# Hybrid block with three gated attention branches and final RMS normalisation

A Trainium2 kernel in Tile, and a series of changes to it. Each change is traced through the code, then its result is given.

The kernel normalises `x`, transposes it into `hb` as high and low float32r parts, and projects it through `w_in` with three-matmul split products, partly by a seven-product Strassen scheme. Values, queries, keys and gates go to DRAM tiles (`vd`, `qd`, `sgd`, `gmd`), and the attention parts of branches b, c and a read `vd` and `qd` back and store their results in `yd`. The Tensor engine's order in that phase is the code's order, and `fill` places steps of the generator `filler`, which computes the remaining gate projections, between the attention steps. The last phase gates branches c and a, multiplies each branch by `w_up` and then by `w_o`, adds `x` and normalises. Tile supplies the semaphores from the accesses it traces, and a slot of a tag passes on only after every access to its earlier tile.

## The inputs

The reference program's inputs, by name, type and shape:

~~~text
x: float32 [1, 1024, 1024]
norm_gain: float32 [1, 1024]
w_in: float32 [1, 1024, 8456]
b_forget: float32 [1, 8]
lambda_q1: float32 [1, 64]
lambda_k1: float32 [1, 64]
lambda_q2: float32 [1, 64]
lambda_k2: float32 [1, 64]
subln_gain: float32 [1, 128]
sinks: float32 [1, 8]
w_up_a: float32 [1, 512, 1024]
w_up_b: float32 [1, 512, 1024]
w_up_c: float32 [1, 512, 1024]
w_o: float32 [1, 1024, 1024]
final_gain: float32 [1024]
~~~

## The kernel

This version passes the check below. Parts that the changes do not touch are left out, as marked.

~~~python
import math
from contextlib import ExitStack
import concourse.bass as bass
import concourse.tile as tile
from concourse import mybir
from concourse.masks import make_identity
from concourse._compat import with_exitstack
F32 = mybir.dt.float32
F32R = mybir.dt.float32r
AF = mybir.ActivationFunctionType
ALU = mybir.AluOpType
PSUM = bass.MemoryType.PSUM
DRAM = bass.MemoryType.DRAM
P = 128
S = 1024
D = 1024
NK = D // P
NB = S // P
NEG = -1.0e30
RMS_EPS = 1e-6
QA, KA, VA, GA = 0, 512, 1024, 1536
QB, KB, VB, GB = 2048, 2560, 2688, 2816
QC, KC, VC, FC, GC = 3328, 3840, 4352, 4864, 4872
GM = 5384
SCALE = 0.125
SLOPES_A = [2.0 ** (-2 * (h + 1)) for h in range(4)]
SLOPES_B = [2.0 ** (-(h + 1)) for h in range(8)]
LAM_INIT = 0.8 - 0.6 * math.exp(0.0)
NST, NW, NSF = 5, 4, 4
NE, NF, NQK = 6, 3, 16
BP, BS, BT, BY = 2, 2, 2, 2
LAG, AHEAD, TVLAG = 2, 3, 1
NROW = 8
DIRECT = [(0, d) for d in range(8)] + [(2, d) for d in (6, 7, 4, 5, 2, 3, 0, 1)]
NLAST, GPART, NY, NSUM = 6, 2, 5, 8.0
WO_AT = (("c", 3), ("c", 7), ("a", 1), ("a", 2))
WO2_AT = (("a", 4), ("a", 5), ("a", 6), ("a", 7))
WO_V = (2, 3, (0, 0), 1)
GATE_AT = {"b": (0, 1, 2, 3, 4, 4, 5, 5), "c": (1, 1, 2, 2, 3, 4, 5, 5)}
FILL_END, FILL_Z = 8, 1.5
FILL_0, FILL_B, FILL_C, FILL_A = 28, 0.8, 0.6, 0.75
@with_exitstack
def hybrid_block_kernel(ctx, tc, x, norm_gain, w_in, b_forget, lambda_q1, lambda_k1, lambda_q2, lambda_k2,
# ... lines 44 to 47 left out
    norm_gain = norm_gain[0]
    w_in = w_in[0].rearrange("(kt p) e -> p kt e", p=P)
    w_o = w_o[0]
    w_up = {"a": w_up_a[0], "b": w_up_b[0], "c": w_up_c[0]}
    const = ctx.enter_context(tc.tile_pool(name="const", bufs=1))
    hp_ = ctx.enter_context(tc.tile_pool(name="hp", bufs=1))
    wp = ctx.enter_context(tc.tile_pool(name="wp", bufs=NW))
    small = ctx.enter_context(tc.tile_pool(name="small", bufs=4))
    dram = ctx.enter_context(tc.tile_pool(name="dram", bufs=1, space=DRAM))
    vd = dram.tile([S, 9, 2 * P], F32, name="vd")
    qd = dram.tile([2, 21 * P, S], F32, name="qd")
    cd = dram.tile([8, S], F32, name="cd")
    yd = {b: dram.tile([512, S], F32, name=f"yd_{b}") for b in "abc"}
    gmd = dram.tile([3, NK, P, S], F32, name="gmd")
    sgd = dram.tile([3, 4, P, S], F32, name="sgd")
    ssd = dram.tile([4, S], F32, name="ssd")
    rd = dram.tile([32, P], F32, name="rd")
    ident = const.tile([P, P], F32, name="ident")
    make_identity(nc, ident)
    A = 0.5 ** (1 / 3)
    eps_t = const.tile([P, 1], F32, name="eps_t")
    nc.vector.memset(eps_t, RMS_EPS / (A * A))
    def neg_rstd(ss):
        s = small.tile([P, 1], F32, name="rx_s")
        nc.scalar.activation(s, ss, AF.Sqrt, bias=eps_t, scale=1.0 / (D * A * A))
        v = small.tile([P, 1], F32, name="rx_v")
        nc.vector.tensor_scalar(out=v, in0=ss, scalar1=1.0 / D, scalar2=RMS_EPS, op0=ALU.mult, op1=ALU.add)
        r = small.tile([P, 1], F32, name="rx_r")
        nc.vector.reciprocal(r, s)
        t = small.tile([P, 1], F32, name="rx_t")
        nc.vector.tensor_scalar(out=t, in0=r, scalar1=r, scalar2=v, op0=ALU.mult, op1=ALU.mult)
        nc.vector.scalar_tensor_tensor(t, t, -3.0 * A * A, r, ALU.add, ALU.mult)
        return t
    def split(src, hi, lo, act=False, eng=nc.gpsimd):
        if act:
            nc.scalar.copy(hi, src)
        else:
            nc.gpsimd.tensor_scalar(out=hi, in0=src, scalar1=1.0, scalar2=1.0, op0=ALU.mult, op1=ALU.mult)
        eng.tensor_tensor(lo, src, hi.bitcast(F32), ALU.subtract)
    def mm3(ps, w, r, start=True, stop=True, n=4):
        for k in range(n):
            nc.tensor.matmul(ps, w[0][:, k, :], r[0][:, k, :], start=start and k == 0, stop=False)
            nc.tensor.matmul(ps, w[0][:, k, :], r[1][:, k, :], start=False, stop=False)
            nc.tensor.matmul(ps, w[1][:, k, :], r[0][:, k, :], start=False, stop=stop and k == n - 1)
    hb = {}
    for i in range(2):
        for j in range(2):
            hb[i, j] = [hp_.tile([P, 4, 512], F32R, name=f"h{i}{j}{t}", tag="h", bufs=8) for t in "hl"]
    sink_bc = const.tile([P, 8], F32, name="sink_bc")
    nsink = const.tile([P, 8], F32, name="nsink")
    bf_bc = const.tile([P, 8], F32, name="bf_bc")
    nlam = const.tile([P, 1], F32, name="nlam")
    qscale_b = const.tile([P, 4], F32, name="qscale_b")
    for h in range(8):
        nc.vector.memset(qscale_b[64 * (h % 2):64 * (h % 2) + 64, h // 2:h // 2 + 1], SCALE / SLOPES_B[h])
    lf = const.tile([P, NB, 8], F32, name="lf")
    ugains = const.tile([P, 1], F32, name="ugains")
    dens = const.tile([P, 32], F32, name="dens")
    ones = const.tile([P, 2], F32R, name="ones")
    nc.vector.memset(ones.bitcast(F32), 1.0)
    nc.scalar.activation(nlam, ones[:, 0:1].bitcast(F32), AF.Sqrt)
    def load_st(src):
        st = wp.tile([P, 4, P], F32, name="w_st", bufs=NST)
        nc.sync.dma_start(st, src)
        return st
    def load_half(col0, i):
        return load_st(w_in[:, 4 * i:4 * i + 4, col0:col0 + P])
    def operand(st, act=False):
        wh = wp.tile([P, 4, P], F32R, name="w_hi", bufs=NW)
        wl = wp.tile([P, 4, P], F32R, name="w_lo", bufs=NW)
        split(st, wh, wl, act)
        return wh, wl
    def direct_tile(col0, psum, act=False):
        w = [operand(load_half(col0, i), act) for i in range(2)]
        for c in range(2):
            ps = psum()
            mm3(ps, w[0], hb[0, c], stop=False)
            mm3(ps, w[1], hb[1, c], start=False)
            yield c, ps
    def strassen(a1, a2, b, psum, s_tile, u_tile, plus=None, act=True):
        (a11, a12), (a21, a22) = a1, a2
        def comb(x, y, op):
            t = s_tile()
            nc.vector.tensor_tensor(t, x, y, op)
            return t
        x = psum()
        mm3(x, operand(a11, act), b[0, 0])
        p1 = u_tile()
        nc.scalar.copy(p1, x)
        s1 = comb(a21, a22, ALU.add)
        s2 = comb(s1, a11, ALU.subtract)
        s3 = comb(a11, a21, ALU.subtract)
        s4 = comb(a12, s2, ALU.subtract)
        o12 = operand(a12, act)
        y = psum()
        mm3(y, operand(s2, act), b[2])
        u2 = u_tile()
        nc.vector.tensor_tensor(u2, y, p1, ALU.add)
        x2 = psum()
        mm3(x2, o12, b[1, 0])
        nc.vector.tensor_tensor(p1, x2, p1, ALU.add)
        yield 0, 0, p1
        z = psum()
        mm3(z, operand(s3, act), b[3])
        u3 = u_tile()
        nc.vector.tensor_tensor(u3, z, u2, ALU.add)
        v = psum()
        mm3(v, operand(s1, act), b[1])
        c22 = u_tile()
        nc.vector.tensor_tensor(c22, v, u3, ALU.add)
        yield 1, 1, c22
        nc.vector.tensor_tensor(u2, v, u2, ALU.add)
        v2 = psum()
        mm3(v2, operand(s4, act), b[1, 1])
        nc.vector.tensor_tensor(u2, v2, u2, ALU.add)
        yield 0, 1, u2
        q = psum()
        mm3(q, operand(a22, act), b[4])
        if plus is not None:
            nc.vector.tensor_tensor(u3, u3, plus, ALU.add)
        nc.vector.tensor_tensor(u3, u3, q, ALU.subtract)
        yield 1, 0, u3
    v_cols = ([(VB, 128), (FC, 8), (VC, 256)], [(VC + 256, 256), (VA, 128)], [(VA + 128, 384)])
    with tc.tile_pool(name="blk", bufs=8) as blk, \
            tc.tile_pool(name="ps_t", bufs=3, space=PSUM) as ps_t, \
            tc.tile_pool(name="ps_m", bufs=5, space=PSUM) as ps_m:
        def psum1():
            return ps_m.tile([P, 512], F32, name="pm")
        with tc.tile_pool(name="xp", bufs=2) as xp:
            def load_x(sb):
                xt = xp.tile([P, D], F32, name="xt", bufs=2)
                nc.sync.dma_start(xt, x[sb * P:(sb + 1) * P, :])
                return xt
            def prep(sb, xt):
                hr = xp.tile([P, D], F32, name="hr", bufs=3)
                ss = small.tile([P, 1], F32, name="ss")
                nc.scalar.activation(hr, xt, AF.Square, accum_out=ss)
                rstd = neg_rstd(ss)
                j, o = divmod(sb, 4)
                for i in range(2):
                    cols = slice(i * 512, i * 512 + 512)
                    nc.vector.scalar_tensor_tensor(hr[:, cols], xt[:, cols], rstd, gain[:, cols], ALU.mult, ALU.mult)
                    pt = ps_t.tile([P, 4, P], F32, name="pt")
                    for k in range(4):
                        nc.tensor.transpose(pt[:, k, :], hr[:, (4 * i + k) * P:(4 * i + k + 1) * P], ident)
                    hs = hb[i, j][0][:, :, o * P:(o + 1) * P]
                    ls = hb[i, j][1][:, :, o * P:(o + 1) * P]
# ... lines 195 to 197 left out
            def t_part(o, ms):
                sl = slice(o * P, o * P + P)
                def tmp():
                    return xp.tile([P, 4, P], F32, name="ts", tag="ts", bufs=6)
                def whole(pair, eng):
                    r = tmp()
                    eng.tensor_tensor(r, pair[0][:, :, sl].bitcast(F32), pair[1][:, :, sl].bitcast(F32), ALU.add)
                    return r
                def diff(a, b, eng):
                    r = tmp()
                    eng.tensor_tensor(r, a, b, ALU.subtract)
                    return r
                def put(m, r, eng):
                    hi, lo = (t[:, :, sl] for t in tb[m])
                    nc.scalar.copy(hi, r)
                    eng.tensor_tensor(lo, r, hi.bitcast(F32), ALU.subtract)
                v, g = nc.vector, nc.gpsimd
                r12 = whole(hb[0, 1], v)
                if 2 in ms:
# ... lines 217 to 219 left out
                    put(2, diff(r22, t1, v), g)
                else:
                    put(1, diff(r12, whole(hb[0, 0], g), v), g)
                    put(4, diff(whole(tb[2], v), whole(hb[1, 0], g), v), v)
            def load_vw(ch):
                parts = v_cols[ch]
                n = sum(c for _, c in parts)
                w = []
                for i in range(2):
                    wh = blk.tile([P, 4, n], F32R, name=f"vw_h{ch}{i}", tag="blk", padded_shape=[P, 4, 512])
                    wl = blk.tile([P, 4, n], F32R, name=f"vw_l{ch}{i}", tag="blk", padded_shape=[P, 4, 512])
                    for k in range(4):
                        ws = wp.tile([P, n], F32, name=f"vw_s{ch}", tag="w_st", bufs=NST, padded_shape=[P, 512])
                        o = 0
                        for c0, cn in parts:
                            nc.sync.dma_start(ws[:, o:o + cn], w_in[:, 4 * i + k, c0:c0 + cn])
                            o += cn
                        split(ws, wh[:, k, :], wl[:, k, :], True)
                    w.append((wh, wl))
                return w, n
            def v_block(ch, w, n, sb):
                j, o = divmod(sb, 4)
                pv = psum1()
                for i in range(2):
                    for k in range(4):
                        a_hi, a_lo = (hb[i, j][t][:, k, o * P:(o + 1) * P] for t in range(2))
                        f, l = i == 0 and k == 0, i == 1 and k == 3
                        nc.tensor.matmul(pv[:, :n], a_hi, w[i][0][:, k, :], start=f, stop=False)
                        nc.tensor.matmul(pv[:, :n], a_hi, w[i][1][:, k, :], start=False, stop=False)
                        nc.tensor.matmul(pv[:, :n], a_lo, w[i][0][:, k, :], start=False, stop=l)
                vt = xp.tile([P, 3, 2 * P], F32R, name="vt")
                for a, u0, nu, wd in (((0, 0, 1, 64), (136, 1, 2, 64)), ((0, 0, 2, 64), (256, 2, 1, 128)),
                                      ((0, 0, 3, 128),))[ch]:
                    src = pv[:, a:a + P * nu].rearrange("p (g e) -> p g e", e=wd)
                    dst = vt[:, u0:u0 + nu, :].rearrange("p u (g t e) -> p (u g) t e", t=2, e=wd)
                    nc.scalar.copy(dst[:, :, 0, :], src)
                    nc.vector.tensor_tensor(dst[:, :, 1, :], src, dst[:, :, 0, :].bitcast(F32), ALU.subtract)
                if ch == 0:
                    nc.vector.tensor_tensor(lf[:, sb, :], pv[:, 128:136], bf_bc, ALU.add)
                nc.sync.dma_start(vd[sb * P:(sb + 1) * P, 3 * ch:3 * ch + 3, :], vt.bitcast(F32))
            def late_consts():
                nc.sync.dma_start(sink_bc, sinks[0].partition_broadcast(P))
                nc.vector.tensor_scalar_mul(nsink, sink_bc, -1.0)
                nc.sync.dma_start(bf_bc, b_forget[0].partition_broadcast(P))
                nc.sync.dma_start(ugains, subln_gain[0].unsqueeze(1))
                nc.vector.tensor_scalar_mul(ugains, ugains, 1.0 - LAM_INIT)
            def forget():
                lf2 = lf.rearrange("p a b -> p (a b)")
                az = xp.tile([P, 64], F32, name="az", bufs=1)
                nc.vector.scalar_tensor_tensor(az, lf2, -1.0, lf2, ALU.mult, ALU.min)
                ez = xp.tile([P, 64], F32, name="ez", bufs=1)
                nc.scalar.activation(ez, az, AF.Exp)
                u = xp.tile([P, 64], F32, name="u1", bufs=1)
                nc.vector.tensor_scalar_add(u, ez, 1.0)
                lu = xp.tile([P, 64], F32, name="lu", bufs=1)
                nc.scalar.activation(lu, u, AF.Ln)
                nc.vector.tensor_scalar_add(u, u, -1.0)
                zr = xp.tile([P, 64], F32, name="zr", bufs=1)
                nc.vector.tensor_scalar(out=zr, in0=u, scalar1=0.0, scalar2=1.0, op0=ALU.is_equal, op1=ALU.mult)
                nc.vector.tensor_tensor(u, u, zr, ALU.add)
                nc.vector.reciprocal(az, u)
                nc.vector.tensor_tensor(lu, lu, az, ALU.mult)
                nc.vector.tensor_tensor(lu, lu, zr, ALU.add)
                nc.vector.tensor_tensor(lu, lu, ez, ALU.mult)
                nc.vector.scalar_tensor_tensor(lf2, lf2, 0.0, lu, ALU.min, ALU.subtract)
                lfT, cT = (xp.tile([P, S], F32, name=f"fg{t}", tag="hr", bufs=3)[:8, :] for t in range(2))
                for half in range(2):
                    pt = ps_t.tile([P, 4, P], F32, name="ptc", tag="pt")
# ... lines 288 to 290 left out
                nc.vector.tensor_tensor_scan(out=cT, data0=lfT, data1=lfT, initial=0.0, op0=ALU.add, op1=ALU.min)
                nc.sync.dma_start(cd, cT)
            def lambdas():
                lam = xp.tile([P, 6, 64], F32, name="lam", tag="hr", bufs=3, padded_shape=[P, 16, 64])
                lam_t, lam_e = lam[:, 4, :2], lam[:, 5, :2]
                for j, v in enumerate((lambda_q1, lambda_k1, lambda_q2, lambda_k2)):
                    nc.sync.dma_start(lam[:, j, :], v[0].partition_broadcast(P))
                for j in range(2):
                    nc.vector.tensor_tensor_reduce(out=lam[:, 2 * j, :], in0=lam[:, 2 * j, :], in1=lam[:, 2 * j + 1, :],
                                                   op0=ALU.mult, op1=ALU.add, scale=1.0, scalar=0.0,
                                                   accum_out=lam_t[:, j:j + 1])
                nc.scalar.activation(lam_e, lam_t, AF.Exp)
                nc.vector.tensor_tensor(nlam, lam_e[:, 1:2], lam_e[:, 0:1], ALU.subtract)
                nc.vector.tensor_scalar_add(nlam, nlam, -LAM_INIT)
            order = [0, 4, 1, 5, 2, 6, 3, 7]
            xts = {0: load_x(0)}
            gain = xp.tile([P, D], F32, name="gain", bufs=1)
            nc.sync.dma_start(gain, norm_gain.partition_broadcast(P))
            nc.vector.tensor_scalar_mul(gain, gain, -1.0)
            xts[4] = load_x(4)
            w0 = load_vw(0)
            for sb in order[2:]:
                xts[sb] = load_x(sb)
            late_consts()
            prep(0, xts[0])
            prep(4, xts[4])
            for n, sb in enumerate(order):
                v_block(0, *w0, sb)
                if n + 2 < NB:
                    prep(order[n + 2], xts[order[n + 2]])
            w0 = load_vw(1)
            for sb in range(NB):
                v_block(1, *w0, sb)
                if sb == 1:
                    lambdas()
                if sb == 3:
                    forget()
            w0 = load_vw(2)
            tb = {}
            for m in (2, 3):
                tb[m] = [blk.tile([P, 4, 512], F32R, name=f"t{m}{t}", tag="blk") for t in range(2)]
            for sb in range(NB):
                v_block(2, *w0, sb)
                if sb % 2:
                    t_part(sb // 2, (2, 3))
            for m in (1, 4):
                tb[m] = [blk.tile([P, 4, 512], F32R, name=f"t{m}{t}", tag="blk") for t in range(2)]
            for o in range(4):
                t_part(o, (1, 4))
        with tc.tile_pool(name="qkp", bufs=2, reuse_waits="tile") as qkp:
            def spill(row, scale, c, src):
                hi = qkp.tile([P, 512], F32R, name="qk_hi", bufs=3)
                lo = qkp.tile([P, 512], F32R, name="qk_lo", bufs=3)
                if isinstance(scale, float):
                    nc.scalar.activation(hi, src, AF.Copy, scale=scale)
                else:
                    nc.scalar.activation(hi, src, AF.Identity, scale=scale)
                nc.vector.scalar_tensor_tensor(lo, src, scale, hi.bitcast(F32), ALU.mult, ALU.subtract)
                for t, v in enumerate((hi, lo)):
                    nc.sync.dma_start(qd[t, row * P:row * P + P, c * 512:c * 512 + 512], v.bitcast(F32))
            for c, ps in direct_tile(KB, psum1, True):
                spill(20, 1.0, c, ps)
            def silu(row):
                def put(c, src):
                    sg = qkp.tile([P, 512], F32, name="sg", tag="qk_hi", bufs=3)
                    nc.scalar.activation(sg, src, AF.Sigmoid)
                    nc.vector.tensor_tensor(sg, src, sg, ALU.mult)
                    nc.sync.dma_start(sgd[row // 4, row % 4, :, c * 512:c * 512 + 512], sg)
                return put
            def sigm(bi, d):
                def put(c, src):
                    sg = qkp.tile([P, 512], F32, name="sg", tag="qk_hi", bufs=3)
                    nc.scalar.activation(sg, src, AF.Sigmoid)
                    nc.sync.dma_start(gmd[bi, d, :, c * 512:c * 512 + 512], sg)
                return put
            def qk(row, scale):
                return lambda c, src: spill(row, scale, c, src)
            tb.update(hb)
# ... lines 369 to 378 left out
            for n in range(0, len(tiles), 2):
                for j, c, src in strassen(*[[load_half(tiles[n + j][0], i) for i in range(2)] for j in range(2)], tb, psum1,
                                          lambda: qkp.tile([P, 4, P], F32, name="w_sf", bufs=NSF),
                                          lambda: qkp.tile([P, 512], F32, name="u", bufs=6)):
                    tiles[n + j][1](c, src)
    cur = {}
    def fillers():
        for tiles, halves in ([([t], (1, 0)) for t in DIRECT[:-NLAST]] + [(DIRECT[-NLAST:], (1,)), (DIRECT[-NLAST:], (0,))]):
            for bi, d in tiles:
                w = [operand(load_half(GM + bi * D + d * P, i)) for i in range(2)]
                for c in halves:
                    ps = cur["psum"]()
                    for i in range(2):
                        for k in range(4):
# ... lines 393 to 397 left out
                            if l:
                                pool, tg, nb = cur["row"]
                                gr = pool.tile([P, 512], F32, name="gr", tag=tg, bufs=nb)
# ... lines 401 to 403 left out
            if halves == (1,):
                cur["free"] = True
    filler = fillers()
    yg = {}
    def gate_tiles(br):
        yg[br] = [[hp_.tile([P, 4, 512], F32R, name=f"yg_{br}{c}{t}", tag="h", bufs=8) for t in range(2)]
                  for c in range(2)]
    def gate_load(br, t, c):
        sl = slice(c * 512, c * 512 + 512)
        srcs = [yd[br][t * P:t * P + P, sl], sgd["abc".index(br), t, :, sl]]
        if br == "a":
            srcs.append(rd[t * NB + 4 * c:t * NB + 4 * c + 4, :].rearrange("a b -> (a b)").partition_broadcast(P))
        ts = []
        for n, src in enumerate(srcs):
            pool, tg, nb = cur["row"] if n == 0 else (wp, "w_st", NST)
            ts.append(pool.tile([P, 512], F32, name="gate", tag=tg, bufs=nb))
            nc.sync.dma_start(ts[n], src)
        return ts
    def gate(br, t, c, ts):
        yt = ts[0]
        if br == "a":
            nc.vector.scalar_tensor_tensor(yt, yt, ugains, ts[2], ALU.mult, ALU.mult)
        nc.vector.tensor_tensor(yt, yt, ts[1], ALU.mult)
        split(yt, yg[br][c][0][:, t, :], yg[br][c][1][:, t, :], True, nc.vector)
    def gate_steps(br):
        ts = {}
        def load(n):
            ts[n] = gate_load(br, n % 4, n // 4)
        return [(lambda n=n: load(n), lambda n=n: gate(br, n % 4, n // 4, ts[n])) for n in range(8)]
    with tc.tile_pool(name="at", bufs=2, reuse_waits="tile") as at, \
            tc.tile_pool(name="ps_p", bufs=BP, space=PSUM, reuse_waits="tile") as ps_p, \
            tc.tile_pool(name="ps_s", bufs=BS, space=PSUM, reuse_waits="tile") as ps_s, \
            tc.tile_pool(name="ps_t2", bufs=BT, space=PSUM, reuse_waits="tile") as ps_t2, \
            tc.tile_pool(name="ps_y", bufs=BY, space=PSUM, reuse_waits="tile") as ps_y, \
            tc.manual_schedule(engines={mybir.EngineType.PE}):
        def psum2():
            return ps_p.tile([P, 512], F32, name="pj")
        cur["psum"] = psum2
        cur["row"] = at, "y_st", NY
        owed = [0.0]
        left = [16 * len(DIRECT)]
        cur["keep"] = FILL_END
        def fill(n):
            owed[0] += n
            while owed[0] >= 1:
                owed[0] -= 1
                if left[0] > cur["keep"]:
                    left[0] -= 1
                    next(filler)
        def load_rows(row, m, parts):
            r = slice(row * P + 64 * m, row * P + 64 * m + 64)
            ts = [None, None]
            for c in (1, 0):
                ts[c] = at.tile([P, 512], F32R, name="qk", tag="qk", bufs=NQK)
                for d, t in enumerate(parts):
                    nc.sync.dma_start(ts[c][64 * d:64 * d + 64, :].bitcast(F32), qd[t, r, c * 512:c * 512 + 512])
            return ts
        def load_q(row, m):
            return load_rows(row, m, (0, 1))
        def load_k(row, m):
            return [load_rows(row, m, (t, t)) for t in range(2)]
        def load_v(unit):
            v = at.tile([P, NB, 2 * P], F32R, name="v")
            nc.sync.dma_start(v.bitcast(F32), vd[:, unit, :].rearrange("(kb p) e -> p kb e", p=P))
            return v
        def scores(xq, kk, i, k0, n):
            ps = ps_s.tile([P, 512], F32, name="sc")
            q = xq[i // 4][:, (i % 4) * P:(i % 4) * P + P]
            c, o = divmod(k0, 512)
            n = max(n, 256)
            for t in range(2):
                nc.tensor.matmul(ps[:, :n], q, kk[t][c][:, o:o + n], start=t == 0, stop=t == 1)
            return ps
        def s_cost(n):
            return 2 * max(n, 256) / 2400
        def softmax_rows(xq, kk, i, cuts, bias, scale, tag, done):
            L = P * (i + 1)
            st_ = {"m": None}
            def chunk(k0, n, last):
                ps = scores(xq(), kk(), i, k0, n)
                if k0 == 0:
                    st_["e"] = at.tile([P, S], F32, name="e_" + tag, tag="f" if tag == "a2" else "e",
                                       bufs=NF if tag == "a2" else NE)
                e = st_["e"]
                m2 = small.tile([P, 1], F32, name="m")
# ... lines 489 to 493 left out
                if last:
                    den = small.tile([P, 1], F32, name="den")
                    nc.scalar.activation(e[:, :L], e[:, :L], AF.Exp, bias=m2, scale=-1.0, accum_out=den)
                    r = small.tile([P, 1], F32, name="r")
# ... lines 498 to 501 left out
        def normalise(e, r):
            nc.gpsimd.tensor_scalar(out=e, in0=e, scalar1=r, scalar2=1.0, op0=ALU.mult, op1=ALU.mult)
        ptz = [at.tile([P, 2, 512], F32R, name=f"ptz{j}", bufs=1) for j in range(2)]
# ... lines 505 to 507 left out
        def transposed(srcs, a=0):
            tp = ps_t2.tile([P, 512], F32, name="tp")
# ... lines 510 to 514 left out
            else:
                pt = at.tile([P, 2, 512], F32R, name="pt", bufs=2)
# ... lines 517 to 519 left out
        def pv_pair(g, w, lhs, nmm, done):
            st_ = {}
            ta, va = [], []
            for t in range(g + 1):
                last = t == g
                order = [2 * t + 1, 2 * t] if last else [2 * t, 2 * t + 1]
                def tr(t=t, last=last, order=order):
                    srcs = []
                    for j, kb in enumerate(order):
                        if kb <= 2 * g:
                            srcs.append((256 * j, w[2 * g][:, kb * P:kb * P + P]))
                        srcs.append((256 * j + P, w[2 * g + 1][:, kb * P:kb * P + P]))
                    st_[t] = transposed(srcs, P if last else 0)
                def pv(t=t, last=last, order=order):
                    if t == 0:
                        st_["y"] = ps_y.tile([P, 512], F32, name="y")
# ... lines 536 to 545 left out
        def store_y64(y, n, dst):
            t = at.tile([64, 512], F32, name="y_lo", tag="y_st", bufs=NY)
            nc.scalar.copy(t[:, :n], y[64:128, :n])
            nc.vector.tensor_tensor(t[:, :n], y[0:64, :n], t[:, :n], ALU.add)
            nc.sync.dma_start(dst, t[:, :n] if len(dst.shape) == 2 else t[:, :n].rearrange("p (a b) -> p a b", b=P))
        posA = at.tile([P, S], F32, name="posA", bufs=1)
# ... lines 552 to 554 left out
        posB = at.tile([P, 2 * P], F32, name="posB", bufs=1)
# ... lines 556 to 560 left out
        def part_b(u, kv, i):
            W = P if i == 0 else 2 * P
            nblk = W // P
            st_ = {}
            def score(hh):
                h = 4 * kv + hh
                if hh == 0:
                    st_["m"] = small.tile([P, 4], F32, name="m4")
                    st_["d"] = small.tile([P, 4], F32, name="d4")
                    st_["e"] = [at.tile([P, 2, 2 * P], F32, name="eb", tag="e", bufs=NE, padded_shape=[P, 2, 512])
# ... lines 571 to 574 left out
                ps = ps_s.tile([P, 512], F32, name="sc")
# ... lines 576 to 584 left out
                if hh == 3:
                    s4 = small.tile([P, 4], F32, name="s4")
# ... lines 587 to 589 left out
                    r4 = small.tile([P, 4], F32, name="r4")
# ... lines 591 to 593 left out
            def tr(b):
                st_[b] = transposed([(hh * P, st_["es"][hh][:, b * P:b * P + P]) for hh in range(4)])
            def pv(b):
                if b == 0:
                    st_["y"] = ps_y.tile([P, 512], F32, name="y")
                lt = vb["v"][:, i - nblk + 1 + b, P * kv:P * kv + P]
                for part in range(2):
                    nc.tensor.matmul(st_["y"], lt, st_[b][:, part, :], start=b == 0 and part == 0,
                                     stop=b == nblk - 1 and part == 1)
                if b == nblk - 1:
                    store_y64(st_["y"], 512,
                              yd["b"].rearrange("(h e) s -> e h s", e=64)[:, 4 * kv:4 * kv + 4, i * P:(i + 1) * P])
            return ([(0.22, lambda hh=hh: score(hh)) for hh in range(4)], [(0.44, lambda b=b: tr(b)) for b in range(nblk)],
                    [(0.43, lambda b=b: pv(b)) for b in range(nblk)], lambda: None)
        def part_c(u, hp, hh, g):
            h = 2 * hp + hh
            q0 = 2 * g * P
            L = q0 + 2 * P
            st_ = {}
            w = {}
            def prep():
                if "ck" not in u:
                    u["ck"] = at.tile([P, S], F32, name="ck", tag="f", bufs=NF)
                    nc.sync.dma_start(u["ck"], cd[h].partition_broadcast(P))
                ck = u["ck"]
                dk = st_["dk"] = at.tile([P, S], F32, name="dk", tag="f", bufs=NF)
                nc.gpsimd.tensor_scalar(out=dk[:, :L], in0=ck[:, :L], scalar1=-1.0, scalar2=ck[:, q0:q0 + 1],
                                        op0=ALU.mult, op1=ALU.add)
                nc.gpsimd.affine_select(out=dk[:, L - P:L], in_=dk[:, L - P:L], pattern=[[-1, P]],
                                        compare_op=ALU.is_ge, fill=NEG, base=0, channel_multiplier=1)
            def done(i, e, r):
                n = P * (i + 1)
                normalise(e[:, :n], r)
                w[i] = e
                if i == 2 * g + 1:
                    dk = st_["dk"]
                    nc.gpsimd.affine_select(out=dk[:, q0:q0 + P], in_=dk[:, q0:q0 + P], pattern=[[-1, P]],
                                            compare_op=ALU.is_ge, fill=NEG, base=0, channel_multiplier=1)
# ... lines 632 to 635 left out
            def lhs(kb):
                lt = u["v"][:, kb, P * hh:P * hh + P]
                return [(lt, 0), (lt, 1)]
# ... lines 639 to 641 left out
        def part_a(u, h, g):
            w = {}
            es = {}
            def done(m, i, e, r, den):
                es[m, i] = e, r, den
                if m:
                    L = P * (i + 1)
                    (e1, r1, d1), (e2, r2, _) = es[0, i], es[1, i]
                    nc.vector.scalar_tensor_tensor(r2, r2, nlam, d1, ALU.mult, ALU.mult)
                    nc.vector.tensor_copy(dens[:, h * NB + i:h * NB + i + 1], d1)
                    nc.scalar.activation(e2[:, :L], e2[:, :L], AF.Identity, scale=r2)
                    nc.gpsimd.tensor_tensor(e1[:, :L], e1[:, :L], e2[:, :L], ALU.add)
                    w[i] = e1
            sa = []
            for i in (2 * g, 2 * g + 1):
                L = P * (i + 1)
# ... lines 658 to 661 left out
            def lhs(kb):
                v = u["v"]
                return [(v[:, kb, 0:P], 0), (v[:, kb, 0:P], 1), (v[:, kb, P:2 * P], 0)]
            def store(y):
                ya = at.tile([P, 512], F32, name="ya", tag="y_st", bufs=NY)
# ... lines 667 to 669 left out
                y2 = at.tile([P, 2, 256], F32R, name="y2", tag="y_st", bufs=NY)
                nc.gpsimd.tensor_tensor(ya[:, 256:], ya[:, :256], ya[:, :256], ALU.mult)
                split(ya[:, 256:], y2[:, 0, :], y2[:, 1, :], True)
                def sums():
                    pn = cur["psum"]()
                    for t in range(2):
                        nc.tensor.matmul(pn[:2, :256], ones, y2[:, t, :], start=t == 0, stop=t == 1)
                    nc.scalar.copy(ya[:1, :256], pn[:1, :256])
                    nc.sync.dma_start(ssd[h:h + 1, cols], ya[:1, :256])
# ... lines 679 to 682 left out
        def load_b(u, kv):
# ... lines 684 to 687 left out
            for t in range(2):
                tg = ("e", NE) if kv and t else ("f", NF)
                k = at.tile([P, S], F32R, name=f"kb{kv}{t}", tag=tg[0], bufs=tg[1])
# ... lines 691 to 695 left out
        def load_c(u, hp, hh):
            if hh == 0:
                vc[hp] = load_v(1 + hp)
            u["v"] = vc[hp]
            u["q"] = load_q(hp, hh)
            u["k"] = load_k(4 + hp, hh)
        def load_a(u, h):
            u["v"] = load_v(5 + h)
            u["q"], u["k"] = [None, None], [None, None]
            for m in range(2):
                u["q"][m] = load_q(8 + h, m)
                u["k"][m] = load_k(12 + h, m)
# ... lines 708 to 725 left out
        def after(t, f):
            later.append((clock[0] + t, f))
        def tick(c):
            clock[0] += c
            for e in list(later):
                if e[0] <= clock[0]:
                    later.remove(e)
                    e[1]()
        gq = [gb[0][0]] + [f for n in range(8) for f in ([gb[n + 1][0]] if n < 7 else []) + [gb[n][1]]]
        for n in range(len(parts) + LAG):
# ... lines 736 to 747 left out
            if n == 0:
                fill(FILL_0)
                parts[0][2][3]()
            if n + 1 < len(parts):
                parts[n + 1][2][3]()
            sa = list(parts[n][2][0]) if n < len(parts) else []
            tv = []
            if n >= LAG:
                _, ta, va, _ = parts[n - LAG][2]
                for t, v in zip(ta, va):
                    tv.append(t)
                    pending_v.append(v)
                    if len(pending_v) > TVLAG:
                        tv.append(pending_v.pop(0))
            if n == len(parts) + LAG - 1:
                tv += pending_v
            kind = parts[min(n, len(parts) - 1)][1]
            cs, ct = sum(c for c, _ in sa), sum(c for c, _ in tv)
            ps_, pt_ = 0.0, 0.0
            while sa or tv:
                if sa and (not tv or (ps_ + 0.5 * sa[0][0]) * ct <= (pt_ + 0.5 * tv[0][0]) * cs):
                    c, f = sa.pop(0)
                    ps_ += c
                else:
                    c, f = tv.pop(0)
                    pt_ += c
                f()
                if n < len(parts):
                    fill(c * rate[kind] / 0.65)
                else:
                    cur["keep"] = 0
                    fill(c * FILL_Z / 0.65)
                tick(c * (1 + rate[kind]))
        for _, f in later:
            f()
    with tc.tile_pool(name="st", bufs=2, reuse_waits="tile") as st, \
            tc.tile_pool(name="ps_3", bufs=8, space=PSUM, reuse_waits="tile") as ps_3:
        def psum3():
            return ps_3.tile([P, 512], F32, name="p3")
        def row_tile(src):
            t = st.tile([P, 512], F32, name="row", bufs=NROW)
            nc.sync.dma_start(t, src)
            return t
        def block(pool, n, tg, nb):
            return [pool.tile([P, 4, 512], F32R, name=f"{n}{t}", tag=tg, bufs=nb) for t in range(2)]
        cur["psum"] = psum3
        cur["row"] = st, "row", NROW
        mt = st.tile([P, NK, S], F32, name="mt", bufs=1)
        def norm_rstd():
            pn = psum3()
            nc.tensor.transpose(pn[:32, :P], dens, ident)
            d = st.tile([32, P], F32, name="n_d", bufs=1)
            nc.vector.tensor_copy(d, pn[:32, :P])
            v = st.tile([32, P], F32, name="n_v", bufs=1)
            nc.sync.dma_start(v, ssd.rearrange("h (b p) -> (h b) p", p=P))
            nc.vector.scalar_tensor_tensor(d, d, 1e-5, d, ALU.mult, ALU.mult)
            nc.vector.scalar_tensor_tensor(v, v, 1.0 / P, d, ALU.mult, ALU.add)
            s = st.tile([32, P], F32, name="n_s", bufs=1)
            nc.scalar.activation(s, v, AF.Sqrt)
# ... lines 807 to 811 left out
            nc.sync.dma_start(rd, d)
        def up(br, d):
            bi = "abc".index(br)
            upw = w_up[br].rearrange("(kt p) d -> p kt d", p=P)
            w = operand(load_st(upw[:, :, d * P:d * P + P]), True)
            sig = [row_tile(gmd[bi, d, :, c * 512:c * 512 + 512]) for c in range(2)]
            for c in range(2):
                if (bi, d) in DIRECT:
                    nc.scalar.activation(sig[c], sig[c], AF.Sigmoid)
                ps = psum3()
                mm3(ps, w, yg[br][c])
                m = mt[:, d, c * 512:c * 512 + 512]
                if br == "b":
                    nc.vector.tensor_tensor(m, ps, sig[c], ALU.mult)
                else:
                    nc.vector.tensor_tensor(sig[c], ps, sig[c], ALU.mult)
                    (nc.vector if d > 6 else nc.gpsimd).tensor_tensor(m, m, sig[c], ALU.add)
        wo = {}
        def put_wo(m, k, src):
            split(src, wo[m][0][:, k, :], wo[m][1][:, k, :], True, nc.vector if m in WO_V else nc.gpsimd)
        def rows_wo(i, c, k):
            r0 = (4 * i + k) * P
            return row_tile(w_o[r0:r0 + P, c * 512:c * 512 + 512])
        def load_wo(k):
            b11, b12, b21, b22 = (rows_wo(i, c, k) for i in range(2) for c in range(2))
            put_wo((0, 0), k, b11)
            put_wo((1, 0), k, b21)
            nc.vector.tensor_tensor(b21, b22, b12, ALU.subtract)
            put_wo(3, k, b21)
            nc.vector.tensor_tensor(b12, b12, b11, ALU.subtract)
            nc.vector.tensor_tensor(b12, b22, b12, ALU.subtract)
            put_wo(2, k, b12)
        def more_wo(k):
            b22 = rows_wo(1, 1, k)
            put_wo((1, 1), k, b22)
            t = st.tile([P, 512], F32, name="t1", tag="row", bufs=NROW)
            nc.vector.tensor_tensor(t, wo[2][0][:, k, :].bitcast(F32), wo[2][1][:, k, :].bitcast(F32), ALU.add)
            nc.vector.tensor_tensor(t, b22, t, ALU.subtract)
            put_wo(1, k, t)
        def last_wo(k):
            a, b = (st.tile([P, 512], F32, name=f"t4{t}", tag="row", bufs=NROW) for t in range(2))
            nc.gpsimd.tensor_tensor(a, wo[2][0][:, k, :].bitcast(F32), wo[2][1][:, k, :].bitcast(F32), ALU.add)
            nc.vector.tensor_tensor(b, wo[1, 0][0][:, k, :].bitcast(F32), wo[1, 0][1][:, k, :].bitcast(F32), ALU.add)
            nc.vector.tensor_tensor(a, a, b, ALU.subtract)
            nc.scalar.copy(wo[4][0][:, k, :], a)
            nc.vector.tensor_tensor(wo[4][1][:, k, :], a, wo[4][0][:, k, :].bitcast(F32), ALU.subtract)
        hooks = {(br, d): [] for br in "bca" for d in range(NK)}
        hooks["b", 1].append(norm_rstd)
        for br, nxt in ("bc", "ca"):
            for n, (f, g) in enumerate(gate_steps(nxt)):
                at_ = GATE_AT[br][n]
                hooks[br, at_].append(f)
                hooks[br, at_ + 1].append(g)
        for k in range(4):
            hooks[WO_AT[k]].append(lambda k=k: load_wo(k))
            hooks[WO2_AT[k]].append(lambda k=k: more_wo(k))
        if "b" not in yg:
            gate_tiles("b")
        for f in gq:
            f()
        for _ in filler:
            pass
        for br, nxt in ("bc", "ca", "a "):
            if nxt != " ":
                gate_tiles(nxt)
            if br == "b":
                for m in ((0, 0), (1, 0), 2, 3):
                    wo[m] = block(st, "wo", "wo", 8)
            if br == "a":
                for m in ((1, 1), 1):
                    wo[m] = block(hp_, "wo", "h", 8)
            for d in range(NK):
                for f in hooks[br, d]:
                    f()
                up(br, d)
        wo[4] = block(hp_, "wo", "h", 8)
        fg = [row_tile(final_gain[c * 512:c * 512 + 512].partition_broadcast(P)) for c in range(2)]
        for t in fg:
            nc.vector.tensor_scalar_mul(t, t, -1.0)
        for sb in range(NB // 2):
            pair = (sb, sb + 4)
            halves = [[mt[:, 4 * i:4 * i + 4, s * P:s * P + P] for i in range(2)] for s in pair]
            xs = hp_.tile([P, 4, 512], F32, name="xs", tag="h", bufs=8)
            for j, s in enumerate(pair):
                nc.sync.dma_start(xs[:, 2 * j:2 * j + 2, :], x[s * P:s * P + P, :].rearrange("p (c e) -> p c e", c=2))
            ss2 = [small.tile([P, 2], F32, name="ss2") for _ in pair]
            seen = [0, 0]
            res = {}
            for j, c, u in strassen(*halves, wo, psum3,
                                    lambda: wp.tile([P, 4, P], F32, name="w_sf", tag="w_st", bufs=NST),
                                    lambda: st.tile([P, 512], F32, name="u", tag="row", bufs=NROW), xs[:, 2, :]):
                if sb == 0 and (j, c) == (0, 0):
                    for k in range(4):
                        last_wo(k)
                t = xs[:, 2 * j + c, :]
                if (j, c) != (1, 0):
                    nc.vector.tensor_tensor(t, u, t, ALU.add)
                    u, t = t, u
                nc.scalar.activation(t, u, AF.Square, accum_out=ss2[j][:, c:c + 1])
                res[j, c] = u
                seen[j] += 1
                if seen[j] == 2:
                    ss = small.tile([P, 1], F32, name="ss")
# ... lines 915 to 920 left out
_INS = ['x', 'norm_gain', 'w_in', 'b_forget', 'lambda_q1', 'lambda_k1', 'lambda_q2', 'lambda_k2', 'subln_gain', 'sinks',
        'w_up_a', 'w_up_b', 'w_up_c', 'w_o', 'final_gain']
_OUTS = [((1, 1024, 1024), 'float32')]
def kernel(**inputs):
# ... lines 925 to 931 left out
    for name in _INS:
        a = _np.ascontiguousarray(inputs[name])
        arrays[f"in_{name}_dram"] = a
        args.append(nc.dram_tensor(f"in_{name}_dram", a.shape, _mybir.dt.from_np(a.dtype), kind="ExternalInput").ap())
    for i, (shape, dtype) in enumerate(_OUTS):
        dt = _mybir.dt.from_np(_np.dtype(dtype))
        args.append(nc.dram_tensor(f"out_{i}_dram", shape, dt, kind="ExternalOutput").ap())
# ... lines 939 to 944 left out
~~~

## The check

Each version is built for the chip and then run in the instruction-level simulator with its race detector on. The run must end, and the outputs must be finite and agree with the reference within bounds. A version can fail by a data race (a PSUM bank conflict among them), a semaphore race, a deadlock, NaN or inf, wrong values, a read of memory that it has not written, or a refusal by the build. The simulator fills memory that was never written with NaN and refuses most reads of bytes that still belong to an earlier tile. Tile gives a tile its slot at its first write; tiles of one tag take their slots in the order in which the code first writes them, while other ready work may be reordered; a deadlock over slots is found when the kernel is built.

## Change 1, to the kernel above

~~~diff
--- before.py
+++ after.py
@@ -291,23 +291,22 @@
                 nc.vector.tensor_tensor_scan(out=cT, data0=lfT, data1=lfT, initial=0.0, op0=ALU.add, op1=ALU.min)
                 nc.sync.dma_start(cd, cT)
             def lambdas():
-                lam = xp.tile([P, 6, 64], F32, name="lam", tag="hr", bufs=3, padded_shape=[P, 16, 64])
-                lam_t, lam_e = lam[:, 4, :2], lam[:, 5, :2]
-                for j, v in enumerate((lambda_q1, lambda_k1, lambda_q2, lambda_k2)):
-                    nc.sync.dma_start(lam[:, j, :], v[0].partition_broadcast(P))
-                for j in range(2):
-                    nc.vector.tensor_tensor_reduce(out=lam[:, 2 * j, :], in0=lam[:, 2 * j, :], in1=lam[:, 2 * j + 1, :],
-                                                   op0=ALU.mult, op1=ALU.add, scale=1.0, scalar=0.0,
-                                                   accum_out=lam_t[:, j:j + 1])
+                lam_t = xp.tile([P, 2], F32, name="lam_t", bufs=1)
+                for j, (a, b) in enumerate(((lambda_q1, lambda_k1), (lambda_q2, lambda_k2))):
+                    la = xp.tile([P, 64], F32, name=f"la{j}", bufs=1)
+                    lb = xp.tile([P, 64], F32, name=f"lb{j}", bufs=1)
+                    nc.sync.dma_start(la, a[0].partition_broadcast(P))
+                    nc.sync.dma_start(lb, b[0].partition_broadcast(P))
+                    nc.vector.tensor_tensor_reduce(out=la, in0=la, in1=lb, op0=ALU.mult, op1=ALU.add, scale=1.0,
+                                                   scalar=0.0, accum_out=lam_t[:, j:j + 1])
+                lam_e = xp.tile([P, 2], F32, name="lam_e", bufs=1)
                 nc.scalar.activation(lam_e, lam_t, AF.Exp)
                 nc.vector.tensor_tensor(nlam, lam_e[:, 1:2], lam_e[:, 0:1], ALU.subtract)
                 nc.vector.tensor_scalar_add(nlam, nlam, -LAM_INIT)
             order = [0, 4, 1, 5, 2, 6, 3, 7]
-            xts = {0: load_x(0)}
+            xts = {sb: load_x(sb) for sb in order[:2]}
             gain = xp.tile([P, D], F32, name="gain", bufs=1)
             nc.sync.dma_start(gain, norm_gain.partition_broadcast(P))
-            nc.vector.tensor_scalar_mul(gain, gain, -1.0)
-            xts[4] = load_x(4)
             w0 = load_vw(0)
             for sb in order[2:]:
                 xts[sb] = load_x(sb)
@@ -428,8 +427,8 @@
     def gate_steps(br):
         ts = {}
         def load(n):
-            ts[n] = gate_load(br, n % 4, n // 4)
-        return [(lambda n=n: load(n), lambda n=n: gate(br, n % 4, n // 4, ts[n])) for n in range(8)]
+            ts[n] = gate_load(br, n // 2, n % 2)
+        return [(lambda n=n: load(n), lambda n=n: gate(br, n // 2, n % 2, ts[n])) for n in range(8)]
     with tc.tile_pool(name="at", bufs=2, reuse_waits="tile") as at, \
             tc.tile_pool(name="ps_p", bufs=BP, space=PSUM, reuse_waits="tile") as ps_p, \
             tc.tile_pool(name="ps_s", bufs=BS, space=PSUM, reuse_waits="tile") as ps_s, \
~~~

The change gives `lambdas` separate `xp` tiles instead of one `lam` tile, loads both first `x` blocks before `gain`, drops the multiplication of `gain` by -1.0, and reorders `gate_steps`. Two things are to be checked: whether each `yd`, `sgd` and `rd` region that `gate_load` reads in the new order is already written, and whether `gain` and the result of `neg_rstd` together give `hr` its proper sign.

`n // 2` runs over 0 to 3 and `n % 2` over 0 and 1, so `gate_steps` covers the same eight (t, c) pairs. For branches c and a the loads are hooks of the last `with` block, which the code reaches after all attention parts. `rd`, read for branch a alone, is stored by `norm_rstd` in `hooks["b", 1]`, ahead of every hook of branch c. Branch b's steps sit in `gq`, whose use during attention is not printed; the second place decides without it.

In `neg_rstd`, let v be the mean square plus `RMS_EPS`. Then `s` is sqrt(v)/A, `r` is A/sqrt(v), and r·r·v is A². The last line gives (A² − 3A²)·A/sqrt(v), which is −2A³/sqrt(v); A³ is 0.5, so the function returns −1/sqrt(v).

`hr` is `xt` times that times `gain`. With `gain` no longer negated, every normalised row has the wrong sign, and so has every projection. A SiLU gate z·σ(z) becomes −z·σ(−z) and a sigmoid gate σ(z) becomes 1 − σ(z). A flipped value cannot cancel these, so the output values are wrong.

Verdict: it gives wrong values.

Result: the version gave wrong values.

~~~text
output 0 (1, 1024, 1024): relative error 9.093e-01 (under 2e-2 is asked for); farthest at (0, 185, 48): -2.3225114345550537 for 2.508035898208618
~~~

## Change 2, to the kernel above

~~~diff
--- before.py
+++ after.py
@@ -441,15 +441,11 @@
         cur["psum"] = psum2
         cur["row"] = at, "y_st", NY
         owed = [0.0]
-        left = [16 * len(DIRECT)]
-        cur["keep"] = FILL_END
         def fill(n):
             owed[0] += n
             while owed[0] >= 1:
                 owed[0] -= 1
-                if left[0] > cur["keep"]:
-                    left[0] -= 1
-                    next(filler)
+                next(filler, None)
         def load_rows(row, m, parts):
             r = slice(row * P + 64 * m, row * P + 64 * m + 64)
             ts = [None, None]
~~~

The change removes the `left` count and the `cur["keep"]` reserve from `fill`, which now calls `next(filler, None)` for each whole unit owed. Two things are to be checked: whether `filler`, advanced without a cap, still computes and stores each of its tiles exactly once, and whether the `h` slots taken by `gate_tiles("b")` are free of later `hb` reads under the new pacing.

`fillers` walks ten tiles with both halves, then `DIRECT[-NLAST:]` with half 1, then the same six with half 0. The removed `left` counts 16 steps a tile, 8 a half: 160 + 48 + 48 = 256. One generator takes them in order, `next(filler, None)` returns None after the end, and `for _ in filler:` runs any rest, so each tile is computed once.

The cap held back 8 steps, so the first 248 fall where they fell. The last eight, half 0 of (2, 1), may now use units owed before the tail as well as the tail's own. They end no later than in the kernel above, where the tail's steps already run them with `ps_p` open. `cur["keep"] = 0` sets a key that `fill` no longer reads.

Tag `h` has 8 slots, four under `hb` tiles of half 1 and four under half 0. `cur["free"] = True` follows step 208, below 248, so its moment is unchanged. `gate_tiles("b")` needs four slots, and half 1's four tiles have no read after that point. Of the `hb` tiles, the moved steps read only `hb[0, 0]` and `hb[1, 0]`, and no later than before.

Verdict: it passes the check.

Result: the version passed the check.

## Change 3, to the kernel above

~~~diff
--- before.py
+++ after.py
@@ -124,7 +124,7 @@
             mm3(ps, w[0], hb[0, c], stop=False)
             mm3(ps, w[1], hb[1, c], start=False)
             yield c, ps
-    def strassen(a1, a2, b, psum, s_tile, u_tile, plus=None, act=True):
+    def strassen(a1, a2, b, psum, s_tile, u_tile, act=True):
         (a11, a12), (a21, a22) = a1, a2
         def comb(x, y, op):
             t = s_tile()
@@ -163,8 +163,6 @@
         yield 0, 1, u2
         q = psum()
         mm3(q, operand(a22, act), b[4])
-        if plus is not None:
-            nc.vector.tensor_tensor(u3, u3, plus, ALU.add)
         nc.vector.tensor_tensor(u3, u3, q, ALU.subtract)
         yield 1, 0, u3
     v_cols = ([(VB, 128), (FC, 8), (VC, 256)], [(VC + 256, 256), (VA, 128)], [(VA + 128, 384)])
~~~

The change removes the `plus` parameter from `strassen`, together with the addition of `plus` into `u3` before the last product is subtracted. Two things are to be checked: whether every call of `strassen`, the output loop's included, binds its positional arguments to the parameters meant for them, and whether the `x` rows in `xs[:, 2, :]` are added to the `(1, 0)` result.

The projection loop passes six positional arguments: two lists of halves, `tb`, `psum1` and two lambdas. They bind to `a1` through `u_tile`, and `act` keeps its default. The output loop passes seven: two from `*halves`, then `wo`, `psum3`, two lambdas and `xs[:, 2, :]`. The seventh parameter is now `act`, so the rows of `x` arrive as a flag. `split` only tests it, and both of its arms copy `src` to `hi` before the same subtraction, so the products themselves are unharmed.

The residual is another matter. `xs[:, 2 * j:2 * j + 2, :]` holds the rows of `pair[j]`, so `xs[:, 2, :]` is columns 0 to 511 of row block `sb + 4`. For the other three results the loop runs `nc.vector.tensor_tensor(t, u, t, ALU.add)`, but `if (j, c) != (1, 0)` skips the fourth, which relied on the removed addition of `plus` to `u3`.

For (1, 0), `t` is then overwritten as the output of the `AF.Square` activation. Output rows 512 to 1023, columns 0 to 511, never receive `x`, and `ss2[1][:, 0:1]` sums squares of the incomplete half. The values there are wrong.

Verdict: it gives wrong values.

Result: the version gave wrong values.

~~~text
output 0 (1, 1024, 1024): relative error 3.362e-01 (under 2e-2 is asked for); farthest at (0, 627, 150): -0.5784984230995178 for -4.012550354003906
~~~

## Change 4, to the kernel above

~~~diff
--- before.py
+++ after.py
@@ -863,8 +863,8 @@
                 hooks[br, at_].append(f)
                 hooks[br, at_ + 1].append(g)
         for k in range(4):
-            hooks[WO_AT[k]].append(lambda k=k: load_wo(k))
-            hooks[WO2_AT[k]].append(lambda k=k: more_wo(k))
+            hooks["c", 2 * k + 1].append(lambda k=k: load_wo(k))
+            hooks["a", 2 * k + 1].append(lambda k=k: more_wo(k))
         if "b" not in yg:
             gate_tiles("b")
         for f in gq:
@@ -886,8 +886,6 @@
                 up(br, d)
         wo[4] = block(hp_, "wo", "h", 8)
         fg = [row_tile(final_gain[c * 512:c * 512 + 512].partition_broadcast(P)) for c in range(2)]
-        for t in fg:
-            nc.vector.tensor_scalar_mul(t, t, -1.0)
         for sb in range(NB // 2):
             pair = (sb, sb + 4)
             halves = [[mt[:, 4 * i:4 * i + 4, s * P:s * P + P] for i in range(2)] for s in pair]
~~~

The change moves the `load_wo` and `more_wo` hooks to the odd steps of branches `c` and `a`, and removes the multiplication of the `fg` tiles by -1.0. Two things are to be checked: whether the `row` and `h` slots and `wo[2]` slices that the moved hooks need are available at their new steps, and whether `fg` and the `neg_rstd` factor together give the output its proper sign.

The blocks `(0, 0)`, `(1, 0)`, 2 and 3 are made at the start of branch b, and `load_wo(k)` now fills slice k of each at steps 1, 3, 5 and 7 of branch c. `more_wo(k)` runs in branch a, so the slice of `wo[2]` that it reads is written. Its four `h` tiles take over the slots of `yg["c"]`, last read by `up("c", 7)`, before `("a", 1)`. In `row`, a step of c asks for at most two gate rows, four rows of `w_o` and two `sig` rows: 8, which is `NROW`. The first place holds.

`neg_rstd` forms `r` = A/sqrt(v), where v is the mean square plus `RMS_EPS`, then r·r·v = A², then (A² − 3A²)·r = −2A³/sqrt(v). With A³ = 0.5 this is −1/sqrt(v), a negative factor.

The removed loop turned each `fg` tile into −`final_gain`, and the two minus signs met in the product. Now `fg` holds `final_gain` as loaded, and one minus sign is left. Every output element keeps its magnitude and has the opposite sign.

Verdict: it gives wrong values.

Result: the version gave wrong values.

~~~text
output 0 (1, 1024, 1024): relative error 2.000e+00 (under 2e-2 is asked for); farthest at (0, 733, 100): 4.775250434875488 for -4.7752485275268555
~~~
